# A change to a kernel

A Trainium2 kernel in Tile. Each change is traced through the code before it is run; then its result is given, and at the end why.

## The inputs

From the reference program:

~~~python
D_MODEL = 1024
BATCH = 1
SEQ = 1024
DEPTH = 2
HEAD_DIM = 64
A_Q_HEADS = 4
A_KV_HEADS = 2
A_RADIUS = 128
B_WIDTH = 256
SHORT_CONV = 3
C_HEADS = 4
C_Q_RANK = 256
C_KV_RANK = 128
C_NOPE_DIM = 64
C_ROPE_DIM = 32
C_V_DIM = 64
C_Q_BLOCK = 128
ROPE_THETA = 10000.0
D_HEADS = 4
D_PATTERNS = ((128, 1), (512, 4), (2048, 16))
REL_BUCKETS = 32
REL_MAX_DISTANCE = 1024
N_BIAS_HEADS = A_Q_HEADS + D_HEADS * len(D_PATTERNS)
MIX_WIDTH = A_Q_HEADS * HEAD_DIM + B_WIDTH + C_HEADS * C_V_DIM + D_HEADS * HEAD_DIM
IN_SPLITS = (A_Q_HEADS * HEAD_DIM, A_KV_HEADS * HEAD_DIM, A_KV_HEADS * HEAD_DIM,
             B_WIDTH, B_WIDTH, B_WIDTH,
             C_Q_RANK, C_KV_RANK, C_ROPE_DIM) + (D_HEADS * HEAD_DIM,) * (3 * len(D_PATTERNS))
IN_WIDTH = sum(IN_SPLITS)
D_FF = ((8 * D_MODEL // 3 + 127) // 128) * 128
FFN_CONV = 3
EPS = 1e-6
NEG = -1e30
kernel_name = 'hybrid_parallel_mixer_encoder'
_drawn_inputs = setup_inputs
def setup_inputs(seed: int = 0) -> dict:
    key = jax.random.key(seed)
    ks = jax.random.split(key, 18)
    f32 = jnp.float32
    def nrm(k, shape, scale):
        return jax.random.normal(k, shape, f32) * scale
    L = DEPTH
    return {
        'x': nrm(ks[0], (BATCH, SEQ, D_MODEL), 1.0),
        'c': nrm(ks[1], (BATCH, D_MODEL), 1.0),
        'positions': jnp.tile(jnp.arange(SEQ, dtype=jnp.int32)[None, :], (BATCH, 1)),
        'rel_bias': nrm(ks[2], (REL_BUCKETS, N_BIAS_HEADS), 0.5),
        'w_mod': nrm(ks[3], (L, D_MODEL, 6 * D_MODEL), 0.5 * D_MODEL ** -0.5),
        'b_mod': nrm(ks[4], (L, 6 * D_MODEL), 0.01),
        'norm_g': 1.0 + nrm(ks[5], (L, 4, D_MODEL), 0.1),
        'w_in': nrm(ks[6], (L, D_MODEL, IN_WIDTH), D_MODEL ** -0.5),
        'a_sink': nrm(ks[7], (L, A_Q_HEADS), 0.5),
        'b_conv': nrm(ks[8], (L, SHORT_CONV, B_WIDTH), SHORT_CONV ** -0.5),
        'c_norm_q': 1.0 + nrm(ks[9], (L, C_Q_RANK), 0.1),
        'c_norm_kv': 1.0 + nrm(ks[10], (L, C_KV_RANK), 0.1),
        'c_w_uq': nrm(ks[11], (L, C_Q_RANK, C_HEADS * (C_NOPE_DIM + C_ROPE_DIM)), C_Q_RANK ** -0.5),
        'c_w_ukv': nrm(ks[12], (L, C_KV_RANK, C_HEADS * (C_NOPE_DIM + C_V_DIM)), C_KV_RANK ** -0.5),
        'w_out': nrm(ks[13], (L, MIX_WIDTH, D_MODEL), MIX_WIDTH ** -0.5),
        'w_up': nrm(ks[14], (L, D_MODEL, 2 * D_FF), D_MODEL ** -0.5),
        'ffn_conv': nrm(ks[15], (L, FFN_CONV, 2 * D_FF), FFN_CONV ** -0.5),
        'w_down': nrm(ks[16], (L, D_FF, D_MODEL), D_FF ** -0.5),
    }
def setup_inputs(seed=0):
    import zlib
    import numpy as np
    out = dict(_drawn_inputs(seed))
    spreads = {}
    factors = {'a_sink': 200.0, 'c_norm_q': 8.0, 'c_norm_kv': 4.906, 'rel_bias': 4.291}
    for name, (base, spread) in spreads.items():
        noise = np.random.default_rng([zlib.crc32(name.encode()), seed]).standard_normal(out[name].shape)
        drawn = base * np.exp(spread * noise) if base else spread * noise
        out[name] = __import__('jax').numpy.asarray(drawn.astype(out[name].dtype))
    for name, factor in factors.items():
        out[name] = (out[name] * factor).astype(out[name].dtype)
    return out
~~~

## The kernel

This version passes the check below. Parts that the changes do not touch are left out, as marked.

~~~python
import math
from contextlib import ExitStack
from itertools import cycle
import numpy as np
import concourse.bass as bass
import concourse.tile as tile
from concourse import mybir
F32 = mybir.dt.float32
F32R = mybir.dt.float32r
I32 = mybir.dt.int32
AF = mybir.ActivationFunctionType
ALU = mybir.AluOpType
AX = mybir.AxisListType
PSUM = bass.MemoryType.PSUM
DRAM = bass.MemoryType.DRAM
DEPTH = 2
D = 1024
S = 1024
KT = 8
DFF = 2816
FT = DFF // 128
EPS = 1e-6
NEG = -1e30
THRESHOLDS = (15, 27, 50, 91, 166, 305, 559)
_P = {}
# ... lines 26 to 30 left out
PW = _o
OH_LEN = (511, 383, 511, 255)
OH_ZERO = (255, 191, 255, 127)
OH_STRIDE = (1, 1, 4, 8)
OH_RADIUS = (128, 64, 64, 128)
OH_STEP = (1, 1, 1, 2)
OH_OFF = (0, 511, 894, 1405)
OH_W = 1660
BIAS_W = (384, 256, 384, 128)
TILES_IN = {"ak": [256], "aq": [0, 128], "cq": [1280, 1408], "ckv": [1536],
# ... lines 41 to 45 left out
ORDER_IN = [(n, i) for n in ("ak", "aq", "dk0", "dq0", "dk1", "dq1", "dk2", "dq2", "bc", "bh", "bb", "cq", "ckv")
            for i in range(len(TILES_IN[n]))]
IDX_IN = {k: j for j, k in enumerate(ORDER_IN)}
def _columns(name, i):
    c = np.arange(TILES_IN[name][i], TILES_IN[name][i] + 128)
    if name == "aq":
        c = np.concatenate([np.arange(64 * i, 64 * i + 64), np.arange(64 * i + 128, 64 * i + 192)])
    return c
def _bucket(rel):
    n = abs(rel)
    b = n if n < 8 else 8 + sum(n >= t for t in THRESHOLDS)
    return b + (16 if rel > 0 else 0)
def _one_hot():
    oh = np.zeros((33, OH_W), np.float32)
    for off, ln, zero, st, rad, step in zip(OH_OFF, OH_LEN, OH_ZERO, OH_STRIDE, OH_RADIUS, OH_STEP):
        for u in range(ln):
            rel = zero - u
            oh[_bucket(rel * st) if abs(rel) <= rad and rel % step == 0 else 32, off + u] = 1.0
    return oh
class Trunk:
    def __init__(self, ctx, tc, a, dbg=None):
        self.ctx, self.tc, self.nc, self.a, self.dbg = ctx, tc, tc.nc, a, dbg or {}
        self.last = None
    def pool(self, name, bufs=1, **kw):
        return self.ctx.enter_context(self.tc.tile_pool(name=name, bufs=bufs, **kw))
    def dump(self, name, ap, idx=None):
        if name in self.dbg:
            t = self.dbg[name]
            self.nc.sync.dma_start(t if idx is None else t[idx], ap)
    def tmp(self, tag):
        return self.t4.tile([128, 1026], F32, name=f"t{tag}", tag=f"t{tag}")[:, :1024]
    def small(self, w=32, dt=F32):
        return self.sm.tile([128, w], dt, name="sm", tag="sm")
    def split(self, hi, lo, src, eng=None):
        self.nc.scalar.activation(hi, src, AF.Copy)
        (eng or self.nc.gpsimd).tensor_sub(lo, src, hi.bitcast(F32))
    def weight(self, src, n=1024, pool=None, tags=("wh", "wl"), eng=None):
        nc = self.nc
        raw = self.raw.tile([128, 1024], F32, name="raw", tag="raw")
        nc.sync.dma_start(raw[:, :n], src)
        wh = (pool or self.w).tile([128, 1024], F32R, name=tags[0], tag=tags[0])
        wl = (pool or self.w).tile([128, 1024], F32R, name=tags[1], tag=tags[1])
        self.split(wh[:, :n], wl[:, :n], raw[:, :n], eng)
        return wh, wl
    def gather(self, src, q, op):
        nc, f = self.nc, q // 32
        t = self.tmp("b")
        nc.vector.transpose(t[:, :q], src)
        r = self.small()
        nc.vector.tensor_reduce(r[:, :f], t[:, :q].rearrange("p (f i) -> p f i", i=32), axis=AX.X, op=op)
        b = self.small()
        nc.vector.tensor_copy(b[0:64, :f], r[64:128, :f])
        nc.vector.tensor_tensor(r[0:64, :f], r[0:64, :f], b[0:64, :f], op=op)
        nc.vector.tensor_copy(b[0:32, :f], r[32:64, :f])
        nc.vector.tensor_tensor(r[0:32, :f], r[0:32, :f], b[0:32, :f], op=op)
        return r
    def replicate(self, r, f):
        self.nc.vector.tensor_copy(r[32:64, :f], r[0:32, :f])
        self.nc.vector.tensor_copy(r[64:128, :f], r[0:64, :f])
    def spread(self, dst, r, f):
        n = dst.shape[0]
        self.nc.vector.transpose(dst.rearrange("p (f i) -> p f i", i=32),
                                 r.unsqueeze(2).broadcast_to([n, f, 32]))
    def rsqrt_mean(self, r, f, n):
        nc = self.nc
        q, y, z = self.small(), self.small(), self.small()
        q, y, z = q[0:32, :f], y[0:32, :f], z[0:32, :f]
        nc.vector.tensor_scalar(q, r[0:32, :f], 1.0 / n, EPS, op0=ALU.mult, op1=ALU.add)
        nc.vector.tensor_scalar(y.bitcast(I32), q.bitcast(I32), 1, None, op0=ALU.logical_shift_right)
        nc.vector.tensor_scalar(y.bitcast(I32), y.bitcast(I32), -1, 0x5F3759DF, op0=ALU.mult, op1=ALU.add)
        for i in range(3):
            nc.vector.tensor_mul(z, y, y)
            nc.vector.tensor_mul(z, z, q)
            nc.vector.tensor_scalar(z, z, -0.5, 1.5, op0=ALU.mult, op1=ALU.add)
            nc.vector.tensor_mul(r[0:32, :f] if i == 2 else y, y, z)
# ... lines 121 to 135 left out
    def setup(self):
        nc, a = self.nc, self.a
        c = self.const
        self.par = c.tile([128, PW], F32, name="par")
        nc.sync.dma_start(self.par, a["par"])
        self.ones = c.tile([128, 1], F32, name="ones")
        nc.vector.memset(self.ones, 1.0)
        self.cact = c.tile([128, KT], F32, name="cact")
        nc.scalar.activation(self.cact, self.par[:, _P["c"]:_P["c"] + KT], AF.Silu)
        self.mod = c.tile([128, DEPTH * 48], F32, name="mod")
        self.gm = c.tile([128, DEPTH * 32], F32, name="gm")
    def open_h(self, name):
        self.hctx = ExitStack()
        p = self.hctx.enter_context(self.tc.tile_pool(name=name, bufs=1, side="right"))
        order = (6, 7, 0, 1, 2, 3, 4, 5)
        t = {k: (p.tile([128, S], F32R, name=f"hh{k}"), p.tile([128, S], F32R, name=f"hl{k}")) for k in order}
        self.hh, self.hl = [t[k][0] for k in range(KT)], [t[k][1] for k in range(KT)]
    def tables(self):
        nc, a, tc = self.nc, self.a, self.tc
        c = self.const
        self.ident = c.tile([128, 128], F32, name="ident")
        nc.sync.dma_start(self.ident, a["ident"])
        self.csk = c.tile([128, 8, 32], F32, name="csk")
        with tc.tile_pool(name="tab", bufs=1) as p:
            oh = p.tile([33, OH_W], F32, name="oh")
            nc.sync.dma_start(oh, a["onehot"])
            tb = p.tile([33, 16], F32, name="tb")
            nc.vector.memset(tb, NEG)
            nc.sync.dma_start(tb[0:32], a["rel_bias"])
            row = p.tile([16, OH_W], F32, name="row")
            for i in range(0, OH_W, 512):
                e = min(OH_W, i + 512)
                ps = self.psc.tile([128, 512], F32, name="pm", tag="psc")
# ... lines 169 to 175 left out
            pi = p.tile([128, 8], I32, name="pi")
            nc.sync.dma_start(pi, a["positions"])
            pf = p.tile([128, 8], F32, name="pf")
            nc.vector.tensor_copy(pf, pi)
            fr = p.tile([128, 16], F32, name="fr")
            nc.sync.dma_start(fr, a["freq"])
            tl = lambda n: p.tile([128, 128], F32, name=n)
# ... lines 183 to 186 left out
            magic = 12582912.0
            def nearest(dst, src, scale):
                nc.vector.tensor_scalar(dst, src, scale, magic, op0=ALU.mult, op1=ALU.add)
                nc.vector.tensor_scalar(dst, dst, magic, None, op0=ALU.subtract)
            def fma(dst, x, s, y):
                nc.vector.scalar_tensor_tensor(dst, x, s, y, op0=ALU.mult, op1=ALU.add)
# ... lines 193 to 216 left out
            tbl = p.tile([128, 8, 64], F32, name="tbl")
# ... lines 218 to 223 left out
            for i in range(2):
                ps = self.psc.tile([128, 512], F32, name="pm", tag="psc")
                for j in range(4):
                    nc.tensor.transpose(ps[0:64, 128 * j:128 * j + 128], tbl[:, 4 * i + j, :], self.ident)
                cs = p.tile([64, 512], F32, name="cs", tag="cs")
                nc.vector.tensor_copy(cs, ps[0:64, :])
                nc.sync.dma_start(self.csd[:, 512 * i:512 * i + 512], cs)
    def mod_chunk(self, l, j):
        nc = self.nc
        ps = self.psc.tile([128, 512], F32, name="pm", tag="psc")
        for u in range(2):
            acc = self.mc.tile([128, 512], F32, name="mc", tag="mc")
            for k in range(KT):
                w = self.mr.tile([128, 512], F32, name="mr", tag="mr")
                at = 1024 * j + 512 * u
                nc.sync.dma_start(w, self.a["w_mod"][l, 128 * k:128 * k + 128, at:at + 512])
                s = self.cact[:, k:k + 1]
                if k == 0:
                    nc.vector.tensor_scalar(acc, w, s, None, op0=ALU.mult)
                else:
                    nc.vector.scalar_tensor_tensor(acc, w, s, acc, op0=ALU.mult, op1=ALU.add)
            for t in range(4):
                nc.tensor.matmul(ps[:, 4 * u + t:4 * u + t + 1], acc[:, 128 * t:128 * t + 128], self.ones,
                                 start=True, stop=True)
        o = l * 48 + j * 8
        nc.vector.tensor_add(self.mod[:, o:o + 8], ps[:, 0:8], self.par[:, _P["bmod"] + o:_P["bmod"] + o + 8])
        g = {1: 0, 2: 1, 4: 2, 5: 3}.get(j)
        if g is not None:
            gm = self.gm[:, l * 32 + g * 8:l * 32 + g * 8 + 8]
            ng = self.par[:, _P["ng"] + l * 32 + g * 8:_P["ng"] + l * 32 + g * 8 + 8]
            if j in (1, 4):
                nc.vector.scalar_tensor_tensor(gm, self.mod[:, o:o + 8], 1.0, ng, op0=ALU.add, op1=ALU.mult)
            else:
                nc.vector.tensor_mul(gm, self.mod[:, o:o + 8], ng)
    def col(self, l, g, k):
        return self.gm[:, l * 32 + g * 8 + k:l * 32 + g * 8 + k + 1]
    def shift(self, l, j, k):
        return self.mod[:, l * 48 + j * 8 + k:l * 48 + j * 8 + k + 1]
    def modulated(self, src, l, g, j, half):
        nc = self.nc
        hs = slice(512 * half, 512 * half + 512)
        rs = self.rstd(src, hs, D)
        for k in range(KT):
            t = self.tmp("abc"[k % 3])[:, :512]
            nc.vector.scalar_tensor_tensor(t, src[k][:, hs], self.col(l, g, k), rs, op0=ALU.mult, op1=ALU.mult)
            nc.scalar.activation(self.hh[k][:, hs], t, AF.Identity, bias=self.shift(l, j, k))
            nc.vector.scalar_tensor_tensor(self.hl[k][:, hs], t, self.shift(l, j, k),
                                           self.hh[k][:, hs].bitcast(F32), op0=ALU.add, op1=ALU.subtract)
    def residual(self, y, l, g, half, xsrc):
        nc = self.nc
        hs = slice(512 * half, 512 * half + 512)
        rs = self.rstd(y, hs, D)
        for k in range(KT):
            x = self.raw.tile([128, 1024], F32, name="raw", tag="raw")[:, :512]
            nc.sync.dma_start(x, xsrc[128 * k:128 * k + 128, hs])
            nc.vector.scalar_tensor_tensor(y[k][:, hs], y[k][:, hs], self.col(l, g, k), rs,
                                           op0=ALU.mult, op1=ALU.mult)
            nc.gpsimd.tensor_add(y[k][:, hs], y[k][:, hs], x)
    def mm3(self, ps, wh, wl, xh, xl, first, last):
        nc = self.nc
        nc.tensor.matmul(ps, wh, xh, start=first, stop=False, skip_group_check=True)
        nc.tensor.matmul(ps, wh, xl, start=False, stop=False, skip_group_check=True)
        return nc.tensor.matmul(ps, wl, xh, start=False, stop=last, skip_group_check=True)
    def project(self, l, name, i):
        wh, wl = self.weight(self.a["w_in"][l, IDX_IN[(name, i)]])
        for half in range(2):
            ps = self.pj.tile([128, 512], F32, name="pj", tag="pj")
            hs = slice(512 * half, 512 * half + 512)
            for k in range(KT):
                ks = slice(128 * k, 128 * k + 128)
                self.mm3(ps, wh[:, ks], wl[:, ks], self.hh[k][:, hs], self.hl[k][:, hs], k == 0, k == KT - 1)
            yield half, ps
    def perm(self, ap, r):
        return ap.rearrange("p (r l) -> p l r", r=r) if r > 1 else ap.unsqueeze(2)
    def heads_k(self, l, name, i, r=1):
        nc = self.nc
        ks = [self.kp.tile([128, S], F32R, name="ks", tag="ks") for _ in range(2)]
        for half, ps in self.project(l, name, i):
# ... lines 302 to 310 left out
    def heads_q(self, l, name, i, r=1):
        nc = self.nc
        qh = [self.qp.tile([128, S], F32R, name="qh", tag="qh") for _ in range(2)]
        ql = self.qlp.tile([128, S], F32R, name="ql", tag="ql")
        for half, ps in self.project(l, name, i):
# ... lines 316 to 323 left out
        return [(qh[h], ql[64 * h:64 * h + 64]) for h in range(2)]
    def tokens(self, ap, tt, r):
        if r == 1:
            return ap[:, 128 * tt:128 * tt + 128]
        n = 8 // r
        return ap.rearrange("p (l r) -> p r l", r=r)[:, tt // n, 128 * (tt % n):128 * (tt % n) + 128]
    def new_v(self):
        v = self.vp.tile([128, 8, 384], F32, name="v", tag="v")
        self.nc.gpsimd.memset(v[:].rearrange("p t (h c) -> p t h c", h=4)[:, :, :, 64:96], 1.0)
        return v
    def put_v(self, v, tt, ps, n):
        dst = v[:, tt, 0:6 * n // 4].rearrange("p (h c) -> p h c", c=96)[:, :, 0:64]
        self.nc.scalar.activation(dst, ps.rearrange("p (h c) -> p h c", c=64), AF.Copy)
    def values(self, l, src, n, r=1, extra=None):
# ... lines 338 to 341 left out
        for tt in range(8):
            ps = self.pj.tile([128, 512], F32, name="pj", tag="pj")
# ... lines 344 to 354 left out
    def bias_tile(self, row, kind):
        nc = self.nc
        b = self.bp.tile([128, 384], F32, name="bias", tag="bias")
        x = self.brep[kind][row % 4, 0:1, 127:128]
        w = BIAS_W[kind]
        nc.sync.dma_start(b[:, :w], bass.AP(tensor=x.tensor, offset=x.offset, ap=[[OH_LEN[kind] - 1, 128], [1, w]]))
        return b
    def behind(self):
        return self.tc.issue_after(self.last.ins) if self.last is not None else ExitStack()
    def scores(self, ps, ks, kt, q, q0, q1, first=True):
        nc = self.nc
        qh, ql = q
        b = ql.start_partition()
        c = slice(128 * kt, 128 * kt + 128)
        with self.behind():
            nc.tensor.matmul(ps, ks[:, c], qh[:, q0:q1], start=first, stop=False, skip_group_check=True)
        self.last = nc.tensor.matmul(ps, ks[b:b + 64, c], ql[:, q0:q1], start=False, stop=True, skip_group_check=True)
    def weigh(self, o, v, h, pieces, s, n, scale=1.0):
        nc = self.nc
        seen = set()
        for at in range(0, n, 512):
            w = min(512, n - at)
            nc.scalar.activation(s[:, at:at + w], s[:, at:at + w], AF.Exp, scale=scale)
            for c0, k, tt, off in pieces:
                if at <= off < at + w:
                    nc.tensor.matmul(o[0:96, c0:c0 + k], v[:, tt, 96 * h:96 * h + 96], s[:, off:off + k],
                                     start=c0 // 512 not in seen, stop=False, skip_group_check=True)
                    seen.add(c0 // 512)
    def denominators(self, o, q, nat=lambda x: x, out=lambda x: x):
        t = self.tmp("n")
        self.nc.vector.transpose(out(t[0:32, :q]), nat(o[64:96, :q]))
        return t[0:32, :q].rearrange("p (f i) -> p f i", i=32)[:, :, 0]
    def normalise(self, dst, src, q, b, den):
        nc, f = self.nc, q // 32
        r = self.small()
        nc.vector.reciprocal(r[0:32, :f], den)
        nc.vector.tensor_copy(r[32:64, :f], r[0:32, :f])
        if b:
            nc.vector.tensor_copy(r[64:128, :f], r[0:64, :f])
        t = self.tmp("n")
        self.spread(t[b:b + 64, :q], r[b:b + 64, :f], f)
        if dst is None:
            dst = t[b:b + 64, :q]
        nc.vector.tensor_mul(dst, src, t[b:b + 64, :q])
        return dst
    def store_mix(self, row, ap):
        self.nc.sync.dma_start(self.mixd[row:row + 64, :], ap)
    def attend_a(self, l, h, ks, q, v, bias):
        nc = self.nc
        o = self.po.tile([128, 1024], F32, name="po", tag="po")
        es = self.small()
        for half in range(2):
            self.half_a(l, h, half, ks, q, v, bias, o, es)
        den = self.denominators(o, 1024)
        nc.vector.tensor_add(es[0:32, :32], es[0:32, :32], den)
        self.store_mix(64 * h, self.normalise(None, o[0:64], 1024, 0, es[0:32, :32]))
    def half_a(self, l, h, half, ks, q, v, bias, o, es):
        nc = self.nc
        base = 512 * half
        s = next(self.sp).tile([128, 2048], F32, name="s", tag="s")
        pieces, cover = [], {0: [], 1: [], 2: []}
        for j in range(8):
            w0 = 128 * (j - 1)
            q0, q1 = max(base, w0), min(base + 512, w0 + 384)
            if q1 <= q0:
                continue
            n = q1 - q0
            ps = self.psc.tile([128, 512], F32, name="psc", tag="psc")
            self.scores(ps[:, :n], ks, j, q, q0, q1)
            off = 512 * (j % 3) + q0 - base
            nc.vector.scalar_tensor_tensor(s[:, off:off + n], ps[:, :n], 0.125, bias[:, q0 - w0:q1 - w0],
                                           op0=ALU.mult, op1=ALU.add)
            pieces.append((q0, n, j, off))
            cover[j % 3].append((q0 - base, q1 - base))
        for slot, c in cover.items():
            at = 0
            for x0, x1 in sorted(c) + [(512, 512)]:
                if x0 > at:
                    nc.gpsimd.memset(s[:, 512 * slot + at:512 * slot + x0], NEG)
                at = x1
        mx = self.tmp("a")[:, :512]
        nc.vector.tensor_max(mx, s[:, 0:512], s[:, 512:1024])
        nc.vector.tensor_max(mx, mx, s[:, 1024:1536])
        r = self.gather(mx, 512, ALU.max)
        sink = self.par[:, _P["sink"] + 4 * l + h:_P["sink"] + 4 * l + h + 1]
        nc.vector.tensor_scalar(r[0:32, :16], r[0:32, :16], sink[0:32], None, op0=ALU.max)
        self.replicate(r, 16)
        m = self.tmp("c")[:, :512]
        self.spread(m, r[:, :16], 16)
        s3 = s[:, 0:1536].rearrange("p (s q) -> p s q", s=3)
        nc.vector.tensor_sub(s3, s3, m.unsqueeze(1).broadcast_to([128, 3, 512]))
        nc.scalar.activation(es[0:32, 16 * half:16 * half + 16], r[0:32, :16], AF.Exp, scale=-1.0, bias=sink[0:32])
        self.weigh(o, v, h // 2, pieces, s, 1536)
    def group_a(self, l):
        nc = self.nc
        ks = self.heads_k(l, "ak", 0)
        qs = self.heads_q(l, "aq", 0)
        self.kr = self.cp.tile([128, 8, 32], F32, name="kr", tag="kr")
        v = self.values(l, self.a["w_av"][l], 128, extra=(self.kr, 32))
        for i in range(2):
            if i:
                qs = self.heads_q(l, "aq", 1)
            for j in range(2):
                h = 2 * j + i
                bias = self.bias_tile(h, 0)
                self.attend_a(l, h, ks[j], qs[j], v, bias)
    def scores_d(self, p, h, ks, q):
        nc = self.nc
        s = next(self.sp).tile([128, 2048], F32, name="s", tag="s")
        bias = self.bias_tile(4 + 4 * p + h, 1 + p)
        pieces = []
        def put(off, ps, n, bc0, reps=1):
            if reps == 1:
                nc.vector.scalar_tensor_tensor(s[:, off:off + n], ps[:, :n], 0.125, bias[:, bc0:bc0 + n],
                                               op0=ALU.mult, op1=ALU.add)
            else:
                w = n // reps
                v3 = lambda x: x.rearrange("p (a b) -> p a b", a=reps)
                nc.vector.scalar_tensor_tensor(v3(s[:, off:off + n]), v3(ps[:, :n]), 0.125,
                                               bias[:, bc0:bc0 + w].unsqueeze(1).broadcast_to([128, reps, w]),
                                               op0=ALU.mult, op1=ALU.add)
        if p == 0:
            for j in range(8):
                w0 = 128 * j - 64
                q0, q1 = max(0, w0), min(S, w0 + 256)
                ps = self.psc.tile([128, 512], F32, name="psc", tag="psc")
                self.scores(ps[:, :q1 - q0], ks, j, q, q0, q1)
                off = 1024 * (j % 2)
                put(off + q0, ps, q1 - q0, q0 - w0)
                for a, b in ((q0, min(q1, 512)), (max(q0, 512), q1)):
                    if b > a:
                        pieces.append((a, b - a, j, off + a))
            nc.gpsimd.memset(s[:, 960:1024], NEG)
            nc.gpsimd.memset(s[:, 1024:1088], NEG)
        elif p == 1:
            for kt in range(2):
                for i in range(0, 4, 2):
                    ps = self.psc.tile([128, 512], F32, name="psc", tag="psc")
                    for u in range(2):
                        r = i + u
                        self.scores(ps[:, 256 * u:256 * u + 256], ks, 2 * r + kt, q, 256 * r, 256 * r + 256,
                                    first=u == 0)
                        pieces.append((256 * r, 256, 2 * r + kt, 1024 * kt + 256 * r))
                    put(1024 * kt + 256 * i, ps, 512, 128 - 128 * kt, 2)
        else:
            for i in range(0, 8, 4):
                ps = self.psc.tile([128, 512], F32, name="psc", tag="psc")
                for u in range(4):
                    j = i + u
                    self.scores(ps[:, 128 * u:128 * u + 128], ks, j, q, 128 * j, 128 * j + 128, first=u == 0)
                    pieces.append((128 * j, 128, j, 128 * j))
                put(128 * i, ps, 512, 0, 4)
        return s, pieces
    def attend_d(self, l, p, h, ks, q, v):
# ... lines 509 to 522 left out
        new = self.dmp.tile([128, 32], F32, name="dm", tag=f"dm{h}")
# ... lines 524 to 530 left out
        o = self.po.tile([128, 1024], F32, name="po", tag="po")
        self.weigh(o, v, h, pieces, s, 1024 * slots)
        b = 64 * (h % 2)
        if h % 2 == 0 and p == 0:
            self.dacc[h // 2] = self.ap.tile([128, S], F32, name="dacc", tag=f"dacc{h // 2}")
        acc = self.dacc[h // 2][b:b + 64]
        den = self.denominators(o, 1024, nat, v3)
        if p == 0:
            self.dden[h] = self.dmp.tile([32, 32], F32, name="dden", tag=f"dden{h}")
# ... lines 540 to 555 left out
    def group_d(self, l, p):
        r = (1, 4, 8)[p]
        ks = self.heads_k(l, f"dk{p}", 0, r)
        qs = self.heads_q(l, f"dq{p}", 0, r)
        v = self.values(l, self.a["w_dv"][l, p], 256, r)
        for i in range(2):
            if i:
                ks = self.heads_k(l, f"dk{p}", 1, r)
                qs = self.heads_q(l, f"dq{p}", 1, r)
            for j in range(2):
                self.attend_d(l, p, 2 * i + j, ks[j], qs[j], v)
    def group_b(self, l):
        nc = self.nc
        for i in range(2):
            cw = lambda t: self.par[:, _P["bconv"] + l * 6 + t * 2 + i:_P["bconv"] + l * 6 + t * 2 + i + 1]
            c = self.kp.tile([128, 1026], F32, name="u", tag="ks")
            t = self.kp.tile([128, 1026], F32, name="u", tag="ks")
            for half, ps in self.project(l, "bc", i):
                nc.scalar.activation(c[:, 512 * half:512 * half + 512], ps, AF.Copy)
            nc.gpsimd.memset(t[:, 0:1], 0.0)
            nc.gpsimd.memset(t[:, 1025:1026], 0.0)
            for half, ps in self.project(l, "bh", i):
                nc.vector.tensor_mul(t[:, 1 + 512 * half:513 + 512 * half], c[:, 512 * half:512 * half + 512], ps)
            o = self.kp.tile([128, 1026], F32, name="u", tag="ks")[:, :1024]
            self.conv3(o, t, cw)
            for half, ps in self.project(l, "bb", i):
                hs = slice(512 * half, 512 * half + 512)
                nc.vector.tensor_mul(o[:, hs], o[:, hs], ps)
            nc.sync.dma_start(self.mixd[256 + 128 * i:384 + 128 * i, :], o)
    def conv3(self, o, t, cw):
        nc = self.nc
        nc.vector.tensor_scalar(o, t[:, 0:1024], cw(0), None, op0=ALU.mult)
        for i in (1, 2):
            nc.vector.scalar_tensor_tensor(o, t[:, i:i + 1024], cw(i), o, op0=ALU.mult, op1=ALU.add)
    def latent_projections(self, l):
        out = {}
        for name, n in (("ckv", 1), ("cq", 2)):
            out[name] = []
            for i in range(n):
                pool, tag = (self.kp, "ks") if name == "ckv" else (self.lr, "lat")
                x = pool.tile([128, S], F32, name="lat", tag=tag)
                for half, ps in self.project(l, name, i):
                    self.nc.scalar.activation(x[:, 512 * half:512 * half + 512], ps, AF.Copy)
                out[name].append(x)
        return out
    def latents(self, l, raws):
        nc = self.nc
        out = {}
        for name, n, g in (("ckv", 1, _P["cnkv"] + l), ("cq", 2, _P["cnq"] + 2 * l)):
            raw = raws[name]
            hi = [self.lp.tile([128, S], F32R, name=f"{name}h{i}") for i in range(n)]
            lo = [self.lp.tile([128, S], F32R, name=f"{name}l{i}") for i in range(n)]
            for half in range(2):
                hs = slice(512 * half, 512 * half + 512)
                rs = self.rstd(raw, hs, 128 * n)
                for i in range(n):
                    nc.vector.scalar_tensor_tensor(raw[i][:, hs], raw[i][:, hs], self.par[:, g + i:g + i + 1], rs,
                                                   op0=ALU.mult, op1=ALU.mult)
                    self.split(hi[i][:, hs], lo[i][:, hs], raw[i][:, hs])
            out[name] = (hi, lo)
        return out
    def key_rope(self):
        nc = self.nc
        kr, kt = self.kr, self.lp.tile([128, 8, 32], F32, name="krt")
        t = self.lp.tile([128, 8, 16], F32, name="krm", tag="krm")
        cos, sin = self.csk[:, :, 0:16], self.csk[:, :, 16:32]
        nc.vector.tensor_mul(kt[:, :, 0:16], kr[:, :, 0:16], cos)
        nc.vector.tensor_mul(t, kr[:, :, 16:32], sin)
        nc.vector.tensor_sub(kt[:, :, 0:16], kt[:, :, 0:16], t)
        nc.vector.tensor_mul(kt[:, :, 16:32], kr[:, :, 16:32], cos)
        t = self.lp.tile([128, 8, 16], F32, name="krm", tag="krm")
        nc.vector.tensor_mul(t, kr[:, :, 0:16], sin)
        nc.vector.tensor_add(kt[:, :, 16:32], kt[:, :, 16:32], t)
        krh = self.lp.tile([128, S], F32R, name="krh")
        krl = self.lp.tile([128, S], F32R, name="krl")
        for i in range(2):
            ps = self.psc.tile([128, 512], F32, name="pm", tag="psc")
            for j in range(4):
                nc.tensor.transpose(ps[0:32, 128 * j:128 * j + 128], kt[:, 4 * i + j, :], self.ident)
            hs = slice(512 * i, 512 * i + 512)
            nc.scalar.activation(krh[64:96, hs], ps[0:32, :], AF.Copy)
            nc.vector.tensor_sub(krl[64:96, hs], ps[0:32, :], krh[64:96, hs].bitcast(F32))
        return krh, krl
    def group_c(self, l, raw):
        nc = self.nc
        lat = self.latents(l, raw)
        (qnh, qnl), (kvh, kvl) = lat["cq"], lat["ckv"]
        kvh, kvl = kvh[0], kvl[0]
        krh, krl = self.key_rope()
        uqh, uql = self.weight(self.a["w_uq"][l])
        ukh, ukl = self.weight(self.a["w_ukv"][l], 512)
        v = self.new_v()
        for tt in range(8):
            ts = slice(128 * tt, 128 * tt + 128)
            ps = self.pj.tile([128, 512], F32, name="pj", tag="pj")
            nc.tensor.matmul(ps[:, :256], kvh[:, ts], ukh[:, 256:512], start=True, stop=False)
            nc.tensor.matmul(ps[:, :256], kvh[:, ts], ukl[:, 256:512], start=False, stop=False)
            nc.tensor.matmul(ps[:, :256], kvl[:, ts], ukh[:, 256:512], start=False, stop=True)
            self.put_v(v, tt, ps[:, :256], 256)
        for h in range(4):
            if h % 2 == 0:
                kh = [self.kp.tile([128, S], F32R, name="ks", tag="ks") for _ in range(2)]
                kl = [self.kp.tile([128, S], F32R, name="ks", tag="ks") for _ in range(2)]
                for half in range(2):
                    hs = slice(512 * half, 512 * half + 512)
                    ps = self.pj.tile([128, 512], F32, name="pj", tag="pj")
                    cs = slice(64 * h, 64 * h + 128)
                    self.mm3(ps, ukh[:, cs], ukl[:, cs], kvh[:, hs], kvl[:, hs], True, True)
                    for j in range(2):
                        src = ps[64 * j:64 * j + 64]
                        nc.scalar.activation(kh[j][0:64, hs], src, AF.Copy)
                        nc.vector.tensor_sub(kl[j][0:64, hs], src, kh[j][0:64, hs].bitcast(F32))
                for j in range(2):
                    nc.gpsimd.tensor_copy(kh[j][64:96, :], krh[64:96, :])
                    nc.gpsimd.tensor_copy(kl[j][64:96, :], krl[64:96, :])
            qh = self.qp.tile([128, S], F32R, name="qh", tag="qh")
            ql = self.qlp.tile([128, S], F32R, name="ql", tag="ql")
            for half in range(2):
                hs = slice(512 * half, 512 * half + 512)
                ps = self.pj.tile([128, 512], F32, name="pj", tag="pj")
                for k in range(2):
                    cs = slice(512 * k + 128 * h, 512 * k + 128 * h + 128)
                    self.mm3(ps, uqh[:, cs], uql[:, cs], qnh[k][:, hs], qnl[k][:, hs], k == 0, k == 1)
                nc.scalar.activation(qh[0:64, hs], ps[0:64], AF.Copy)
                nc.vector.tensor_sub(ql[0:64, hs], ps[0:64], qh[0:64, hs].bitcast(F32))
                t, u = self.tmp("c"), self.tmp("n")
                nc.vector.tensor_mul(t[64:96, :512], ps[64:96], self.cs[64:96, hs])
                nc.vector.tensor_mul(u[64:96, :512], ps[96:128], self.cs[96:128, hs])
                nc.gpsimd.tensor_add(t[64:96, :512], t[64:96, :512], u[64:96, :512])
                self.split(qh[64:96, hs], ql[64:96, hs], t[64:96, :512])
            o = self.po.tile([128, 1024], F32, name="po", tag="po")
            for quarter in range(4):
                self.attend_c(l, h, quarter, kh[h % 2], kl[h % 2], qh, ql, v, o)
            self.store_mix(512 + 64 * h, self.normalise(None, o[0:64], 1024, 0, self.denominators(o, 1024)))
    def attend_c(self, l, h, quarter, kh, kl, qh, ql, v, o):
        nc = self.nc
        q0 = 256 * quarter
        qs = slice(q0, q0 + 256)
        s = next(self.sp).tile([128, 2048], F32, name="s", tag="s")
        pieces = []
        for i in range(4):
            ps = self.psc.tile([128, 512], F32, name="psc", tag="psc")
            for u in range(2):
                kt = 2 * i + u
                ts = slice(128 * kt, 128 * kt + 128)
                with self.behind():
                    self.last = self.mm3(ps[:, 256 * u:256 * u + 256], kh[0:96, ts], kl[0:96, ts], qh[0:96, qs],
                                         ql[0:96, qs], u == 0, True)
                pieces.append((q0, 256, kt, 256 * kt))
            nc.scalar.activation(s[:, 512 * i:512 * i + 512], ps, AF.Copy)
        mx = self.tmp("a")
        nc.vector.tensor_max(mx, s[:, 0:1024], s[:, 1024:2048])
        nc.vector.tensor_max(mx[:, :512], mx[:, 0:512], mx[:, 512:1024])
        nc.vector.tensor_max(mx[:, :256], mx[:, 0:256], mx[:, 256:512])
        r = self.gather(mx[:, :256], 256, ALU.max)
        self.replicate(r, 8)
        m = self.tmp("c")[:, :256]
        self.spread(m, r[:, :8], 8)
        for i in range(2):
            s3 = s[:, 1024 * i:1024 * i + 1024].rearrange("p (s q) -> p s q", s=4)
            nc.vector.tensor_sub(s3, s3, m.unsqueeze(1).broadcast_to([128, 4, 256]))
        self.weigh(o, v, h, pieces, s, 2048, 96.0 ** -0.5)
    def mixer(self, l):
        tc, nc = self.tc, self.nc
        with ExitStack() as e:
            p = lambda n, b: e.enter_context(tc.tile_pool(name=f"{n}{l}", bufs=b))
            sp, self.cp = p("sp", 4), p("cp", 1)
            self.sp = cycle([sp])
            self.vp, self.kp, self.qp, self.qlp = p("vp", 1), p("kp", 4), p("qp", 2), p("qlp", 1)
            with ExitStack() as e2:
                p2 = lambda n, b: e2.enter_context(tc.tile_pool(name=f"{n}{l}", bufs=b))
                self.bp, self.ap, self.dmp = p2("bp", 1), p2("ap", 1), p2("dmp", 2)
                self.dm, self.dacc, self.dden = {}, {}, {}
                self.group_a(l)
                for i in range(3):
                    if l == 0:
                        self.mod_chunk(0, (2, 4, 3)[i])
                    self.group_d(l, i)
                self.group_b(l)
            with tc.tile_pool(name=f"lr{l}", bufs=2) as self.lr:
                raw = self.latent_projections(l)
                self.hctx.close()
                with tc.tile_pool(name=f"lp{l}", bufs=1, side="right") as self.lp, ExitStack() as e3:
                    sq = e3.enter_context(tc.tile_pool(name=f"sq{l}", bufs=2, side="right"))
                    self.sp = cycle([sp, sq, sp])
                    self.cs = self.lp.tile([128, S], F32, name="cs")
                    nc.sync.dma_start(self.cs[64:128, :], self.csd)
                    self.group_c(l, raw)
    def project_out(self, l, y):
        nc = self.nc
        with self.tc.tile_pool(name=f"wo{l}", bufs=1) as wo:
            ws = [self.weight(self.a["w_out"][l, m], pool=wo if m < 7 else None,
                              tags=(f"oh{m}", f"ol{m}") if m < 7 else ("wh", "wl")) for m in range(8)]
            for k in range(KT):
                raw = self.raw.tile([128, 1024], F32, name="raw", tag="raw")
                nc.sync.dma_start(raw, self.mixd[128 * k:128 * k + 128, :])
                for half in range(2):
                    hs = slice(512 * half, 512 * half + 512)
                    self.split(self.hh[k][:, hs], self.hl[k][:, hs], raw[:, hs], nc.vector)
            for half in range(2):
                hs = slice(512 * half, 512 * half + 512)
                for m in range(8):
                    ps = self.pj.tile([128, 512], F32, name="pj", tag="pj")
                    for k in range(KT):
                        ks = slice(128 * k, 128 * k + 128)
                        self.mm3(ps, ws[m][0][:, ks], ws[m][1][:, ks], self.hh[k][:, hs], self.hl[k][:, hs],
                                 k == 0, k == KT - 1)
                    nc.scalar.activation(y[m][:, hs], ps, AF.Copy)
    def ffn(self, l, y):
        nc = self.nc
        with ExitStack() as e:
            p = lambda n, b: e.enter_context(self.tc.tile_pool(name=f"{n}{l}", bufs=b))
            fw, fa = p("fw", 4), p("fa", 3)
            def up_weights(m):
                return self.weight(self.a["w_up"][l, m], pool=fw, tags=("uh", "ul"))
            def up(w, u, half):
                ps = self.pj.tile([128, 512], F32, name="pj", tag="pj")
                hs = slice(512 * half, 512 * half + 512)
                for k in range(KT):
                    ks = slice(128 * k, 128 * k + 128)
                    self.mm3(ps, w[0][:, ks], w[1][:, ks], self.hh[k][:, hs], self.hl[k][:, hs], k == 0, k == KT - 1)
                nc.scalar.activation(u[:, 1 + 512 * half:513 + 512 * half], ps, AF.Copy)
            def gated(t):
                ws = [up_weights(m) for m in (t, FT + t)]
                us = []
                for i in range(2):
                    u = self.t4.tile([128, 1026], F32, name=f"u{i}", tag="t" + "cn"[i])
# ... lines 783 to 796 left out
                ah = fa.tile([128, S], F32R, name="ah", tag="ah")
                al = fa.tile([128, S], F32R, name="al", tag="al")
                self.split(ah[:], al[:], cv[0][:])
                return ah, al
            def down(c, acts, wd):
                for half in range(2):
                    hs = slice(512 * half, 512 * half + 512)
                    for m in range(8):
                        ms = slice(128 * m, 128 * m + 128)
                        ps = self.psc.tile([128, 512], F32, name="psc", tag="psc")
# ... lines 807 to 823 left out
    def background(self, l, j):
        if l == 0 and j == 0:
            self.mod_chunk(0, 5)
        elif l + 1 < DEPTH and j < 7:
            self.mod_chunk(l + 1, (1, 0, 2, 4, 3, 5)[j - 1])
    def run(self):
        nc, tc, a = self.nc, self.tc, self.a
        self.const = self.pool("const")
        self.raw, self.w = self.pool("raw", 2), self.pool("w", 2)
        self.t4, self.sm, self.mc, self.mr = (self.pool(n, b) for n, b in (("t4", 1), ("sm", 8), ("mc", 1), ("mr", 2)))
        self.pj, self.psc = self.pool("pj", 2, space=PSUM), self.pool("psc", 2, space=PSUM)
        self.po = self.pool("po", 2, space=PSUM)
        dram = self.pool("dram", 1, space=DRAM)
        self.mixd = dram.tile([D, S], F32, name="mixd")
        self.xd = dram.tile([D, S], F32, name="xd")
        self.brow = dram.tile([16, OH_W], F32, name="brow")
        self.csd = dram.tile([64, S], F32, name="csd")
        self.brep = [dram.tile([4, 128, n], F32, name=f"brep{i}") for i, n in enumerate(OH_LEN)]
        self.setup()
        xsrc = a["x"]
        def residuals(name):
            ctx = ExitStack()
            p = ctx.enter_context(tc.tile_pool(name=name, bufs=1))
            return ctx, [p.tile([128, S], F32, name=f"y{k}") for k in range(KT)]
        ctx, y = residuals("yin")
# ... lines 849 to 895 left out
    def packed(w):
        return w.reshape(KT, 128, -1).transpose(1, 0, 2).reshape(128, -1)
# ... lines 898 to 921 left out
def build(tc, aps, dbg=None):
    with ExitStack() as ctx:
        Trunk(ctx, tc, aps, dbg).run()
def kernel(**inputs):
# ... lines 926 to 930 left out
    for n, v in arrays.items():
        aps[n] = nc.dram_tensor(f"in_{n}_dram", v.shape, mybir.dt.from_np(v.dtype), kind="ExternalInput").ap()
        feed[f"in_{n}_dram"] = v
    aps["out"] = nc.dram_tensor("out_0_dram", (D, S), F32, kind="ExternalOutput").ap()
# ... lines 935 to 939 left out
~~~

## The check

Each version is built for the chip and then run in the instruction-level simulator with its race detector on. The run must end, and the outputs must be finite and agree with the reference within bounds. A version can fail by a data race, a semaphore race, a deadlock, NaN or inf, wrong values, a read of memory that it has not written, or a refusal by the build. The simulator fills memory that was never written with NaN and refuses most reads of bytes that still belong to an earlier tile. Tile gives a tile its slot at its first write; tiles of one tag take their slots in the order in which the code first writes them, while other ready work may be reordered; a deadlock over slots is found when the kernel is built.

## Change 1, to the kernel above

~~~diff
--- before.py
+++ after.py
@@ -411,7 +411,7 @@
     def half_a(self, l, h, half, ks, q, v, bias, o, es):
         nc = self.nc
         base = 512 * half
-        s = next(self.sp).tile([128, 2048], F32, name="s", tag="s")
+        s = self.sp.tile([128, 2048], F32, name="s", tag="s")
         pieces, cover = [], {0: [], 1: [], 2: []}
         for j in range(8):
             w0 = 128 * (j - 1)
@@ -460,7 +460,7 @@
                 self.attend_a(l, h, ks[j], qs[j], v, bias)
     def scores_d(self, p, h, ks, q):
         nc = self.nc
-        s = next(self.sp).tile([128, 2048], F32, name="s", tag="s")
+        s = self.sp.tile([128, 2048], F32, name="s", tag="s")
         bias = self.bias_tile(4 + 4 * p + h, 1 + p)
         pieces = []
         def put(off, ps, n, bc0, reps=1):
@@ -587,22 +587,16 @@
         nc.vector.tensor_scalar(o, t[:, 0:1024], cw(0), None, op0=ALU.mult)
         for i in (1, 2):
             nc.vector.scalar_tensor_tensor(o, t[:, i:i + 1024], cw(i), o, op0=ALU.mult, op1=ALU.add)
-    def latent_projections(self, l):
-        out = {}
-        for name, n in (("ckv", 1), ("cq", 2)):
-            out[name] = []
-            for i in range(n):
-                pool, tag = (self.kp, "ks") if name == "ckv" else (self.lr, "lat")
-                x = pool.tile([128, S], F32, name="lat", tag=tag)
-                for half, ps in self.project(l, name, i):
-                    self.nc.scalar.activation(x[:, 512 * half:512 * half + 512], ps, AF.Copy)
-                out[name].append(x)
-        return out
-    def latents(self, l, raws):
+    def latents(self, l):
         nc = self.nc
         out = {}
         for name, n, g in (("ckv", 1, _P["cnkv"] + l), ("cq", 2, _P["cnq"] + 2 * l)):
-            raw = raws[name]
+            raw = []
+            for i in range(n):
+                x = self.lr.tile([128, S], F32, name=f"{name}r{i}")
+                for half, ps in self.project(l, name, i):
+                    nc.scalar.activation(x[:, 512 * half:512 * half + 512], ps, AF.Copy)
+                raw.append(x)
             hi = [self.lp.tile([128, S], F32R, name=f"{name}h{i}") for i in range(n)]
             lo = [self.lp.tile([128, S], F32R, name=f"{name}l{i}") for i in range(n)]
             for half in range(2):
@@ -617,17 +611,19 @@
     def key_rope(self):
         nc = self.nc
         kr, kt = self.kr, self.lp.tile([128, 8, 32], F32, name="krt")
-        t = self.lp.tile([128, 8, 16], F32, name="krm", tag="krm")
+        t = self.lr.tile([128, 8, 16], F32, name="krm")
         cos, sin = self.csk[:, :, 0:16], self.csk[:, :, 16:32]
         nc.vector.tensor_mul(kt[:, :, 0:16], kr[:, :, 0:16], cos)
         nc.vector.tensor_mul(t, kr[:, :, 16:32], sin)
         nc.vector.tensor_sub(kt[:, :, 0:16], kt[:, :, 0:16], t)
         nc.vector.tensor_mul(kt[:, :, 16:32], kr[:, :, 16:32], cos)
-        t = self.lp.tile([128, 8, 16], F32, name="krm", tag="krm")
         nc.vector.tensor_mul(t, kr[:, :, 0:16], sin)
         nc.vector.tensor_add(kt[:, :, 16:32], kt[:, :, 16:32], t)
-        krh = self.lp.tile([128, S], F32R, name="krh")
-        krl = self.lp.tile([128, S], F32R, name="krl")
+        return kt
+    def key_rows(self, kt):
+        nc = self.nc
+        krh = self.cq.tile([128, S], F32R, name="krh")
+        krl = self.cq.tile([128, S], F32R, name="krl")
         for i in range(2):
             ps = self.psc.tile([128, 512], F32, name="pm", tag="psc")
             for j in range(4):
@@ -636,14 +632,48 @@
             nc.scalar.activation(krh[64:96, hs], ps[0:32, :], AF.Copy)
             nc.vector.tensor_sub(krl[64:96, hs], ps[0:32, :], krh[64:96, hs].bitcast(F32))
         return krh, krl
-    def group_c(self, l, raw):
-        nc = self.nc
-        lat = self.latents(l, raw)
+    def group_c(self, l, lat, kt):
+        nc = self.nc
         (qnh, qnl), (kvh, kvl) = lat["cq"], lat["ckv"]
         kvh, kvl = kvh[0], kvl[0]
-        krh, krl = self.key_rope()
+        ukh, ukl = self.weight(self.a["w_ukv"][l], 512)
         uqh, uql = self.weight(self.a["w_uq"][l])
-        ukh, ukl = self.weight(self.a["w_ukv"][l], 512)
+        krh, krl = self.key_rows(kt)
+        def keys(i):
+            kh = [self.ck.tile([128, S], F32R, name="kh", tag="kh") for _ in range(2)]
+            kl = [self.ck.tile([128, S], F32R, name="kl", tag="kl") for _ in range(2)]
+            for half in range(2):
+                hs = slice(512 * half, 512 * half + 512)
+                ps = self.pj.tile([128, 512], F32, name="pj", tag="pj")
+                cs = slice(128 * i, 128 * i + 128)
+                self.mm3(ps, ukh[:, cs], ukl[:, cs], kvh[:, hs], kvl[:, hs], True, True)
+                for j in range(2):
+                    src = ps[64 * j:64 * j + 64]
+                    nc.scalar.activation(kh[j][0:64, hs], src, AF.Copy)
+                    nc.vector.tensor_sub(kl[j][0:64, hs], src, kh[j][0:64, hs].bitcast(F32))
+            for j in range(2):
+                nc.gpsimd.tensor_copy(kh[j][64:96, :], krh[64:96, :])
+                nc.gpsimd.tensor_copy(kl[j][64:96, :], krl[64:96, :])
+            return list(zip(kh, kl))
+        def queries(h):
+            qh = self.qp.tile([128, S], F32R, name="qh", tag="qh")
+            ql = self.cq.tile([128, S], F32R, name="qlc", tag="qlc", bufs=2)
+            for half in range(2):
+                hs = slice(512 * half, 512 * half + 512)
+                ps = self.pj.tile([128, 512], F32, name="pj", tag="pj")
+                for k in range(2):
+                    cs = slice(512 * k + 128 * h, 512 * k + 128 * h + 128)
+                    self.mm3(ps, uqh[:, cs], uql[:, cs], qnh[k][:, hs], qnl[k][:, hs], k == 0, k == 1)
+                nc.scalar.activation(qh[0:64, hs], ps[0:64], AF.Copy)
+                nc.vector.tensor_sub(ql[0:64, hs], ps[0:64], qh[0:64, hs].bitcast(F32))
+                t = self.cq.tile([128, 512], F32, name="rt", tag="rt")
+                u = self.cq.tile([128, 512], F32, name="ru", tag="ru")
+                nc.vector.tensor_mul(t[64:96], ps[64:96], self.cs[64:96, hs])
+                nc.vector.tensor_mul(u[64:96], ps[96:128], self.cs[96:128, hs])
+                nc.gpsimd.tensor_add(t[64:96], t[64:96], u[64:96])
+                self.split(qh[64:96, hs], ql[64:96, hs], t[64:96])
+            return qh, ql
+        ks, qs = keys(0), queries(0)
         v = self.new_v()
         for tt in range(8):
             ts = slice(128 * tt, 128 * tt + 128)
@@ -653,45 +683,20 @@
             nc.tensor.matmul(ps[:, :256], kvl[:, ts], ukh[:, 256:512], start=False, stop=True)
             self.put_v(v, tt, ps[:, :256], 256)
         for h in range(4):
-            if h % 2 == 0:
-                kh = [self.kp.tile([128, S], F32R, name="ks", tag="ks") for _ in range(2)]
-                kl = [self.kp.tile([128, S], F32R, name="ks", tag="ks") for _ in range(2)]
-                for half in range(2):
-                    hs = slice(512 * half, 512 * half + 512)
-                    ps = self.pj.tile([128, 512], F32, name="pj", tag="pj")
-                    cs = slice(64 * h, 64 * h + 128)
-                    self.mm3(ps, ukh[:, cs], ukl[:, cs], kvh[:, hs], kvl[:, hs], True, True)
-                    for j in range(2):
-                        src = ps[64 * j:64 * j + 64]
-                        nc.scalar.activation(kh[j][0:64, hs], src, AF.Copy)
-                        nc.vector.tensor_sub(kl[j][0:64, hs], src, kh[j][0:64, hs].bitcast(F32))
-                for j in range(2):
-                    nc.gpsimd.tensor_copy(kh[j][64:96, :], krh[64:96, :])
-                    nc.gpsimd.tensor_copy(kl[j][64:96, :], krl[64:96, :])
-            qh = self.qp.tile([128, S], F32R, name="qh", tag="qh")
-            ql = self.qlp.tile([128, S], F32R, name="ql", tag="ql")
-            for half in range(2):
-                hs = slice(512 * half, 512 * half + 512)
-                ps = self.pj.tile([128, 512], F32, name="pj", tag="pj")
-                for k in range(2):
-                    cs = slice(512 * k + 128 * h, 512 * k + 128 * h + 128)
-                    self.mm3(ps, uqh[:, cs], uql[:, cs], qnh[k][:, hs], qnl[k][:, hs], k == 0, k == 1)
-                nc.scalar.activation(qh[0:64, hs], ps[0:64], AF.Copy)
-                nc.vector.tensor_sub(ql[0:64, hs], ps[0:64], qh[0:64, hs].bitcast(F32))
-                t, u = self.tmp("c"), self.tmp("n")
-                nc.vector.tensor_mul(t[64:96, :512], ps[64:96], self.cs[64:96, hs])
-                nc.vector.tensor_mul(u[64:96, :512], ps[96:128], self.cs[96:128, hs])
-                nc.gpsimd.tensor_add(t[64:96, :512], t[64:96, :512], u[64:96, :512])
-                self.split(qh[64:96, hs], ql[64:96, hs], t[64:96, :512])
+            (kh, kl), (qh, ql) = ks[h % 2], qs
+            if h == 1:
+                ks = keys(1)
+            if h < 3:
+                qs = queries(h + 1)
             o = self.po.tile([128, 1024], F32, name="po", tag="po")
             for quarter in range(4):
-                self.attend_c(l, h, quarter, kh[h % 2], kl[h % 2], qh, ql, v, o)
+                self.attend_c(l, h, quarter, kh, kl, qh, ql, v, o)
             self.store_mix(512 + 64 * h, self.normalise(None, o[0:64], 1024, 0, self.denominators(o, 1024)))
     def attend_c(self, l, h, quarter, kh, kl, qh, ql, v, o):
         nc = self.nc
         q0 = 256 * quarter
         qs = slice(q0, q0 + 256)
-        s = next(self.sp).tile([128, 2048], F32, name="s", tag="s")
+        s = self.sp.tile([128, 2048], F32, name="s", tag="s")
         pieces = []
         for i in range(4):
             ps = self.psc.tile([128, 512], F32, name="psc", tag="psc")
@@ -718,29 +723,31 @@
     def mixer(self, l):
         tc, nc = self.tc, self.nc
         with ExitStack() as e:
-            p = lambda n, b: e.enter_context(tc.tile_pool(name=f"{n}{l}", bufs=b))
-            sp, self.cp = p("sp", 4), p("cp", 1)
-            self.sp = cycle([sp])
+            def p(n, b, ctx=e, **kw):
+                return ctx.enter_context(tc.tile_pool(name=f"{n}{l}", bufs=b, **kw))
+            self.cp = p("cp", 1)
             self.vp, self.kp, self.qp, self.qlp = p("vp", 1), p("kp", 4), p("qp", 2), p("qlp", 1)
             with ExitStack() as e2:
-                p2 = lambda n, b: e2.enter_context(tc.tile_pool(name=f"{n}{l}", bufs=b))
-                self.bp, self.ap, self.dmp = p2("bp", 1), p2("ap", 1), p2("dmp", 2)
+                self.bp, self.ap, self.dmp = p("bp", 1, e2), p("ap", 1, e2), p("dmp", 2, e2)
+                self.sp = p("sp", 4, e2)
                 self.dm, self.dacc, self.dden = {}, {}, {}
                 self.group_a(l)
                 for i in range(3):
                     if l == 0:
                         self.mod_chunk(0, (2, 4, 3)[i])
                     self.group_d(l, i)
+            self.lp = p("lp", 1)
+            with tc.tile_pool(name=f"lr{l}", bufs=1) as self.lr:
+                lat = self.latents(l)
+                kt = self.key_rope()
                 self.group_b(l)
-            with tc.tile_pool(name=f"lr{l}", bufs=2) as self.lr:
-                raw = self.latent_projections(l)
-                self.hctx.close()
-                with tc.tile_pool(name=f"lp{l}", bufs=1, side="right") as self.lp, ExitStack() as e3:
-                    sq = e3.enter_context(tc.tile_pool(name=f"sq{l}", bufs=2, side="right"))
-                    self.sp = cycle([sp, sq, sp])
-                    self.cs = self.lp.tile([128, S], F32, name="cs")
-                    nc.sync.dma_start(self.cs[64:128, :], self.csd)
-                    self.group_c(l, raw)
+            self.hctx.close()
+            with ExitStack() as e3:
+                self.cq, self.ck = p("cq", 1, e3, side="right"), p("ck", 3, e3, side="right")
+                self.sp = p("sc", 5, e3, side="right")
+                self.cs = self.cq.tile([128, S], F32, name="cs")
+                nc.sync.dma_start(self.cs[64:128, :], self.csd)
+                self.group_c(l, lat, kt)
     def project_out(self, l, y):
         nc = self.nc
         with self.tc.tile_pool(name=f"wo{l}", bufs=1) as wo:
~~~

### Trace

1. Hunks in order.
 - `half_a`, `scores_d`, `attend_c`: `next(self.sp)` becomes `self.sp.tile`, tag `s`.
 - `latents`: absorbs `latent_projections`; raw tiles `ckvr0`, `cqr0`, `cqr1` come from `lr`.
 - `key_rope`: one `krm` tile in `lr`; returns `kt`.
 - `key_rows`: `krh`, `krl` move to pool `cq`.
 - `group_c`: weights loaded in the other order; `keys(i)` uses tags `kh`, `kl` of `ck`; `queries(h)` uses `qh`, `qlc`, `rt`, `ru`; both run ahead of the attention.
 - `mixer`: `sp` moves into `e2`; `lp` moves left; `group_b` follows `latents`; `cq`, `ck`, `sc` open on the right after `hctx.close()`.

2. Does any user of `self.sp` meet a wrong object? `self.sp = p("sp", 4, e2)` is set before `group_a` and `group_d`. It is replaced by `self.sp = p("sc", 5, e3, side="right")` before `group_c`. `group_b`, `latents` and `key_rope` draw no `s` tile in printed lines. All three printed `next` calls are converted, so each name is a pool at each use.

3. Do the raw latents survive? With `bufs=1` `cqr0` and `cqr1`, which are live together, need a tag each. The names differ (`{name}r{i}`), and `open_h` already depends on distinct names giving distinct slots in a one-buffer pool. `raw` is built for the current `name`, both halves are written by the activation, then `rstd(raw, hs, 128 * n)` and the in-place scaling read them. `hi` and `lo` are in `lp`, which lives in `e` to the end of `mixer`, so closing `lr` removes only raws and `krm`. `kt` is also in `lp`. The body of `rstd` is left out, but its arguments keep their shapes.

4. `krm` is now a single tile written twice: `tensor_mul(t, ..., sin)`, read by `tensor_sub`, then `tensor_mul(t, kr[:, :, 0:16], sin)`. All are VectorE instructions on one tile. Tile tracks the write-after-read and read-after-write from the access history. `kr` comes from `cp` in `e`, filled in `group_a` through `extra=(self.kr, 32)`; the writing lines are left out and unchanged.

5. Are `hh` and `hl` still live for all readers? `latents` and `group_b` both call `project`, and both precede `self.hctx.close()`. After it, `group_c` reads only `lat`, `kt`, weights and `cs`. The right stack then opens `cq`, `ck`, `sc`, closed together by `e3`. On the left, `e2` is popped before `lp` opens and `lr` is popped before `e` ends. The nesting is last-in, first-out on both sides.

6. Slots of `kh` and `kl`, three each.
 - `keys(0)`: slots 0 and 1.
 - h = 0: attention reads pair-0 head 0, slot 0.
 - h = 1: `(kh, kl), (qh, ql) = ks[h % 2], qs` binds the old pair's second element first, then `keys(1)`: its first tile takes slot 2, its second needs slot 0, whose last reader is head 0's attention, earlier in the code. Head 1 reads slot 1, untouched.
 - h = 2 and 3 read `ks[0]`, `ks[1]` of the new pair, in slots 2 and 0.
 
 No slot waits on a later instruction, so no cycle arises here. Columns: `128 * i` for i = 0, 1 equals the old `64 * h` for h = 0, 2.

7. Slots of `qh` (2) and `qlc` (2): `queries(0)`, `queries(1)` fill both. At h = 1 `queries(2)` needs head 0's slot; at h = 2 `queries(3)` needs head 1's. Both releases come from earlier attention. `h < 3` stops a fifth call. The tuple is bound before `qs` is replaced, so head h gets its own queries.

8. Could TensorE block, since projections for h + 1 precede head h's scores? Projections use `pj`, scores use `psc`, outputs use `po`. At h = 1 a `pj` bank may be held until `kh` slot 0 is free, but head 0's score and weigh matmuls need no `pj`. `behind()` only adds edges to an earlier matmul, `self.last`; projections are traced outside it. `key_rows` uses `psc` before any attention. No circular wait is visible.

9. Weights: `ukh` and `uqh` are the only `wh` tiles in `group_c`, with two slots. `ukh` is last read by `keys(1)`, `uqh` by `queries(3)`; the next `weight` call is outside `mixer`. `put_v` reads `ukh[:, 256:512]`, inside the 512 columns loaded.

10. First writes. `rt`, `ru`: rows 64:96 are written by the multiplies before `tensor_add` and `split` read those rows. `kh` rows 0:64 come from PSUM and 64:96 from `krh`; scores read `0:96`. `qh` and `ql` are likewise filled on 0:96. `cs[64:128]` is loaded from `csd` before use. The GpSimd add has only SBUF operands, and its two inputs start at partition 64. PSUM stays with ScalarE and VectorE.

11. Space in `group_c`, bytes per partition.
 - Left: `kr` 1024, `v` 12288, `ks` 4 × 4128 = 16512 (width 1026 rounded to 32 B), `qh` 8192, `ql` 4096, `lp` 6 × 4096 + 1024 = 25600. Sum 67712.
 - Right: `cq` = 8192 (`krh`, `krl`) + 8192 (`qlc`) + 4096 (`rt`, `ru`) + 4096 (`cs`) = 24576; `ck` 24576; `sc` 40960. Sum 90112.
 - Common: `raw` 8192, `w` 16384, `t4` with tags a, b, c, n 16512, `sm` 1024, `mc` 2048, `mr` 4096. Sum 48256.
 
 Total 206080 before `const`. The Trainium skill gives about 208 KiB usable, leaving about 6,800. `const` holds `ident` 512, `csk` 1024, `mod` 384, `gm` 256, small columns, and `par`. `PW` is left out; the visible uses plus 264 FFN taps suggest about 460 columns, 1.8 KiB. That makes about 4.1 KiB, with some 2.7 KiB to spare. A fifth `t4` tag in an unseen line would break it; none is printed.

12. The other phases. `e2`: 65536 for `h`, 86656 for the mixer pools, 48256 common: unchanged from the passing code. The `latents` phase: 67712 + 12800 + 65536 + 48256 = 194304, below it.

13. `qlc` passes `bufs=2` to `tile()` in a one-buffer pool. No printed line of the old code uses that argument. It is consistent with slots belonging to a tag, yet its acceptance rests on the builder.

14. Weighing: dataflow, slot order and first writes all close. The riskiest new access is the second `kh` tile of `keys(1)` landing on slot 0, closed by head 0's attention preceding it in the loop and by the early binding `ks[h % 2], qs`. The residual risk is a build refusal from the tight space or the `bufs` argument. The forecast is a pass.

Verdict before the run: it passes the check (chance of passing: 76 in 100).

### Result

The version passed the check.

## Why change 1 passed

A near version was refused by the build:

~~~text
ValueError: Not enough space for pool "sc0" with 40 kb per partition, max_allocated=0 in MemoryType.SB. There was 34.59375 kb per partition left
  Pool allocated at kernel.py:727
  line 943, in kernel: build(tc, aps)
  line 930, in build: with ExitStack() as ctx:
~~~

From that version to this one:

~~~diff
--- before.py
+++ after.py
@@ -744,5 +744,5 @@
             self.hctx.close()
             with ExitStack() as e3:
-                self.cq, self.ck = p("cq", 1, e3, side="right"), p("ck", 4, e3, side="right")
+                self.cq, self.ck = p("cq", 1, e3, side="right"), p("ck", 3, e3, side="right")
                 self.sp = p("sc", 5, e3, side="right")
                 self.cs = self.cq.tile([128, S], F32, name="cs")
~~~

The tightest point in `mixer` is the last pool that it opens, `self.sp = p("sc", 5, e3, side="right")`: five `[128, 2048]` F32 tiles, 8192 B each, 40960 B (40 KiB).

The near version differs only in `p("ck", 4, e3, side="right")`. The tags `kh` and `kl` hold one 4096 B tile per buffer, so four buffers take 32768 B and three take 24576 B. The message gives 34.59375 KiB left (35424 B) for a pool of 40 KiB, short by 5536 B. Going from 4 to 3 frees 8192 B: 43616 B left, 2656 B after `sc`. The rule, that a pool is refused when its bytes per partition do not fit, comes from the message.

Three buffers bring reuse that four would not. `keys(0)` takes slots 0 and 1; `keys(1)` takes 2, then 0 again. Slot 0 belongs to head 0, whose `attend_c` calls come earlier in the loop. `(kh, kl), (qh, ql) = ks[h % 2], qs` binds head 1's tiles (slot 1) before `ks = keys(1)` replaces the list. So the write to slot 0 waits only for earlier instructions, and no cycle forms.

On a chip. No chip run of this version is shown, and a pass in the simulator leaves that open.

The trace in hindsight. Step 11 decided it, with step 6. Two details of the trace are off, without effect on the verdict. Step 9 says that `put_v` reads `ukh[:, 256:512]`; the matmuls before it read those columns, and `put_v` reads only `ps`. Step 5's list of what `group_c` reads omits `self.ident`, which `key_rows` takes from `const`. Step 11's sums recount: 67712 + 90112 + 48256 = 206080, leaving about 6,800 of about 212,800; the printed `par` uses come to 194 columns plus 264 taps, 458. Its "some 2.7 KiB to spare" compares with 2656 B (2.59 KiB) from the message. The width `PW`, and with it `par` in `const`, was estimated, since the lines that add up `PW` are left out. Steps 3 and 4 leaned on unprinted bodies of `rstd` and `values`. The result settles step 13's doubt: `bufs=2` in `tile()` is accepted, and step 11's fear of a fifth `t4` tag.

To carry over. When a change opens new pools beside long-lived ones, add up every pool live at the tightest opening, counting each tag times its buffers; then check that a lowered buffer count reuses only slots whose readers come earlier in the code.
